# A change to a kernel

A Trainium2 kernel in raw Bass. Each change is traced through the code before it is run; then its result is given, and at the end why.

## The inputs

From the reference program:

~~~python
D_MODEL = 1024
BATCH = 1
SEQ = 128
DEPTH = 1
DEC_BATCH = 1
DEC_SEQ = 1024
PAST_LEN = 128
GRID_W = 64
D_MIX = D_MODEL
N_HEADS_A = 4
HEAD_DIM_A = 64
V_DIM_A = 2 * HEAD_DIM_A
D_ATTN = N_HEADS_A * V_DIM_A
D_RG = D_MIX - D_ATTN
RG_BLOCKS = 8
RG_BLOCK_W = D_RG // RG_BLOCKS
RG_C = 8.0
CONV_W = 4
CONV_PAD_LEFT = 2
D_FF = 2816
N_MOD = 9
D_IN = 3 * D_ATTN + 2 * D_RG
ROPE_BASE = 10000.0
QBLOCK = 128
EPS = 1e-6
kernel_name = 'hymba_diffattn_rglru_macaron_dit_step'
_drawn_inputs = setup_inputs
def setup_inputs(seed: int = 0) -> dict:
    key = jax.random.key(seed)
    ks = jax.random.split(key, 32)
    f32 = jnp.float32
    nrm = lambda kk, shape, s: jax.random.normal(kk, shape, f32) * s
    a0 = jax.random.uniform(ks[24], (DEPTH, 2, D_RG), f32, 0.9, 0.999)
    return {
        'x_prompt': nrm(ks[0], (BATCH, SEQ, D_MODEL), 1.0),
        'x_sample': nrm(ks[1], (DEC_BATCH, DEC_SEQ, D_MODEL), 1.0),
        'cache_attn_k': nrm(ks[2], (DEC_BATCH, DEPTH, PAST_LEN, N_HEADS_A, 2 * HEAD_DIM_A), 1.0),
        'cache_attn_v': nrm(ks[3], (DEC_BATCH, DEPTH, PAST_LEN, N_HEADS_A, V_DIM_A), 1.0),
        'state_rglru': nrm(ks[4], (DEC_BATCH, DEPTH, 2, D_RG), 0.5),
        'c': nrm(ks[5], (DEC_BATCH, D_MODEL), 1.0),
        'c_ctx': nrm(ks[6], (D_MODEL,), 1.0),
        'norm_g': 1.0 + nrm(ks[7], (DEPTH, 3, D_MODEL), 0.01),
        'w_mod': nrm(ks[8], (DEPTH, D_MODEL, N_MOD * D_MODEL), D_MODEL ** -0.5),
        'b_mod': nrm(ks[9], (DEPTH, N_MOD * D_MODEL), 0.01),
        'ffn_w_gate': nrm(ks[10], (DEPTH, 2, D_MODEL, D_FF), D_MODEL ** -0.5),
        'ffn_w_up': nrm(ks[11], (DEPTH, 2, D_MODEL, D_FF), D_MODEL ** -0.5),
        'ffn_w_down': nrm(ks[12], (DEPTH, 2, D_FF, D_MODEL), D_FF ** -0.5),
        'w_in': nrm(ks[13], (DEPTH, D_MODEL, D_IN), D_MODEL ** -0.5),
        'w_out': nrm(ks[14], (DEPTH, D_MIX, D_MODEL), D_MIX ** -0.5),
        'diff_lambda': nrm(ks[15], (DEPTH, 4, HEAD_DIM_A), 0.1),
        'subln_g': 1.0 + nrm(ks[16], (DEPTH, V_DIM_A), 0.01),
        'conv_w': nrm(ks[17], (DEPTH, CONV_W, D_RG), CONV_W ** -0.5),
        'conv_b': nrm(ks[18], (DEPTH, D_RG), 0.01),
        'rg_w_r': nrm(ks[19], (DEPTH, 2, RG_BLOCKS, RG_BLOCK_W, RG_BLOCK_W), RG_BLOCK_W ** -0.5),
        'rg_b_r': nrm(ks[20], (DEPTH, 2, D_RG), 0.01),
        'rg_w_i': nrm(ks[21], (DEPTH, 2, RG_BLOCKS, RG_BLOCK_W, RG_BLOCK_W), RG_BLOCK_W ** -0.5),
        'rg_b_i': nrm(ks[22], (DEPTH, 2, D_RG), 0.01),
        'rg_lambda': jnp.log(a0) - jnp.log1p(-a0),
        'final_g': 1.0 + nrm(ks[23], (D_MODEL,), 0.01),
    }
def setup_inputs(seed=0):
    import zlib
    import numpy as np
    out = dict(_drawn_inputs(seed))
    spreads = {}
    factors = {'cache_attn_k': 36.832,
     'cache_attn_v': 32.208,
     'state_rglru': 13.732,
     'norm_g': 5.923,
     'b_mod': 2.69,
     'subln_g': 200.0,
     'conv_b': 13.313,
     'rg_b_r': 48.387,
     'rg_b_i': 35.796,
     'final_g': 197.181}
    for name, (base, spread) in spreads.items():
        noise = np.random.default_rng([zlib.crc32(name.encode()), seed]).standard_normal(out[name].shape)
        drawn = base * np.exp(spread * noise) if base else spread * noise
        out[name] = __import__('jax').numpy.asarray(drawn.astype(out[name].dtype))
    for name, factor in factors.items():
        out[name] = (out[name] * factor).astype(out[name].dtype)
    return out
~~~

## The kernel

This version passes the check below. Parts that the changes do not touch are left out, as marked.

~~~python
import math
from contextlib import ExitStack
import numpy as np
import concourse.bass as bass
from concourse import mybir
F32 = mybir.dt.float32
F32R = mybir.dt.float32r
ACT = mybir.ActivationFunctionType
ALU = mybir.AluOpType
AX = mybir.AxisListType
P = 128
D = 1024
KT = D // P
CTX = 128
LAT = 1024
T = CTX + LAT
CH = 384
NC = T // CH
FF = 2816
FT = FF // P
NG = FT // 2
NH = 4
DH = 64
RGT = 4
NB_MOD = 18
PRE = NB_MOD - NG
SLOTS = 5
EPS = 1e-6
KEY_TILES = [1] + [9] * 8
GROUP0 = [0] + [1 + 3 * t for t in range(9)]
GROUPS = GROUP0[9]
MIX_ORDER = (4, 5, 6, 7, 0, 1, 2, 3)
LAM_INIT = 0.8 - 0.6 * math.exp(0.0)
KEYS = T + 128
GRID_W = 64
XC = (0, 7)
def chunk(c):
    return slice(c * CH, (c + 1) * CH)
def conds(c):
    if c == 0:
        return [(0, 0, CTX), (1, CTX, CH)]
    return [(1, c * CH, (c + 1) * CH)]
def build(nc, a, out):
    ctx = ExitStack()
    with ctx:
        def sem(name):
            return ctx.enter_context(nc.semaphore(name))
        def sb(name, shape, dt=F32, stack=ctx):
            return stack.enter_context(nc.sbuf_tensor("sb_" + name, shape, dt))
# ... lines 50 to 65 left out
        tmp = sb("tmp", [P, 4, CH])
# ... lines 67 to 90 left out
        wiH = sb("wiH", [P, 2, 1024], F32R, mid)
        wiL = sb("wiL", [P, 2, 1024], F32R, mid)
# ... lines 93 to 97 left out
            cosT = sb("cosT", [P, LAT], F32, s)
            sinT = sb("sinT", [P, LAT], F32, s)
            swp = sb("swp", [P, LAT], F32, s)
# ... lines 101 to 107 left out
            rec = sb("rec", [P, 3, 2], F32, s)
# ... lines 109 to 120 left out
            pr = sb("pr", [P, 2, 2, T], F32, s)
            pTH = sb("pTH", [P, 2, 9, P], F32R, s)
            pTL = sb("pTL", [P, 2, 9, P], F32R, s)
        xd = nc.dram_tensor("x_spilled", [KT, P, T], F32, kind="Internal").ap()
        ps = ctx.enter_context(nc.psum_tensor("ps", [P, 8, 512], F32))
# ... lines 126 to 138 left out
        step = sem("step")
# ... lines 140 to 163 left out
        gate_ev = sem("gate_ev")
        rg_a = sem("rg_a")
        rg_e = sem("rg_e")
        rg_m = sem("rg_m")
        rg_s = sem("rg_s")
        rg_y = sem("rg_y")
        gelu = sem("gelu")
        rg_out = sem("rg_out")
        acst = sem("acst")
        outs = sem("outs")
        lam_p = sem("lam_p")
        lam_e = sem("lam_e")
        roped = sem("roped")
        pp_hi = sem("pp_hi")
        pp_lo = sem("pp_lo")
        s_ready = sem("s_ready")
        mx_ready = sem("mx_ready")
        e_done = sem("e_done")
        pd_ready = sem("pd_ready")
        t_ready = sem("t_ready")
        t_hi = sem("t_hi")
        t_lo = sem("t_lo")
        o_ready = sem("o_ready")
        o_half = sem("o_half")
        o_done = sem("o_done")
        o_ss = sem("o_ss")
        o_sd = sem("o_sd")
        o_nrm = sem("o_nrm")
        ot_ready = sem("ot_ready")
        mix_hi = sem("mix_hi")
        mix_lo = sem("mix_lo")
        xback = sem("xback")
        w_ready = sem("w_ready")
        w_x = sem("w_x")
        y_done = sem("y_done")
        passed = [sem(f'passed{e}') for e in range(2)]
        y_out = sem("y_out")
        gw = tmp[:].rearrange("p a b -> p (a b)")[:, 0:1024]
        SMALLS = ((cin[:], "c"), (bmod[:], "bmod"), (ng[:], "ng"), (fg[:], "fg"), (convw[:], "convw"),
                  (convb[:], "convb"), (gbias[:], "gbias"), (glam[:, 0], "glam"), (h0[:], "h0"),
                  (subg[:], "subg"), (sel[:], "sel"))
        N_SMALL = 16 * len(SMALLS)
        N_ACST = 16 * 6
        FIRST = {"g0": 3, "u0": 4}
        F1 = {"m0": (0, 0), "m1": (1, 0), "m2": (2, 0), "m3": (3, 0), "g1": (4, 0),
              "u1": (0, 1), "d0": (1, 1), "d1": (2, 1), "g0": (3, 1), "u0": (4, 1)}
        F2 = {"g1": (0, 0), "u1": (1, 0), "d0": (2, 0), "d1": (0, 1), "g0": (1, 1), "u0": (2, 1)}
        used_f1 = [0, 0, 0, 1, 1]
        used_in = [2 * NG, 2 * NG, 2 * NG, 2 * NG, 2 * NG]
        used_wo = [used_in[0] + 8, used_in[1] + 8, used_in[2] + 2, used_in[3] + 2, used_in[4]]
        used_f2 = [used_wo[0] + 4, used_wo[1] + 4, used_wo[2]]
        def nth(z, item, i):
            slot, j = (F1, F2)[z][item]
            base = used_f1[slot] if z == 0 else used_f2[slot] + (slot > 0)
            return slot, i * 2 + (base + j)
        def stats_bank(z, c):
            return 4 + c if z == 0 else 7
        def first(z, item):
            if z == 0:
                return FIRST[item], 0
            slot = {"g0": 1, "u0": 2}[item]
            return slot, used_f2[slot]
        blk = ctx.enter_context(nc.Block())
        def alone(eng):
            eng.sem_inc(passed[eng is nc.vector], 1)
        @blk.sync
        def _(sp):
            def load_raw(slot, n, src):
                sp.wait_ge(raw_used[slot], n + 1)
                sp.dma_start(raw[:, slot], src).then_inc(raw_full[slot], 16)
            def ffn_loads(z, i, last):
                if z == 0:
                    for q in range(4):
                        load_raw(*nth(z, f"m{q}", i), a["w_mod"][i + PRE, q])
                load_raw(*nth(z, "g1", i), a["w_gate"][i * 2 + (z * FT + 1)])
                load_raw(*nth(z, "u1", i), a["w_up"][i * 2 + (z * FT + 1)])
                load_raw(*nth(z, "d0", i), a["w_down"][i * 2 + z * FT])
                load_raw(*nth(z, "d1", i), a["w_down"][i * 2 + (z * FT + 1)])
                if not last:
                    load_raw(*nth(z, "g0", i), a["w_gate"][i * 2 + (z * FT + 2)])
                    load_raw(*nth(z, "u0", i), a["w_up"][i * 2 + (z * FT + 2)])
# ... lines 245 to 269 left out
            sp.wait_ge(rg_out, RGT)
            sp.dma_start(out["h"], hout[:]).then_inc(outs, 16)
            for dst, name in ((cosT, "cos"), (sinT, "sin"), (vc, "vc"), (ident, "ident")):
                sp.dma_start(dst[:], a[name]).then_inc(acst, 16)
            sp.dma_start(kc[:], a["kc"].rearrange("h p t -> p h t")).then_inc(acst, 16)
            sp.dma_start(dl[:].rearrange("p a b -> p (a b)"), a["dl"].partition_broadcast(P)).then_inc(acst, 16)
            with sp.Fori(0, 3) as i:
                for f in range(2):
                    load_raw(f, i + (used_in[f] + 5), a["w_in"][i * 2 + (10 + f)])
            sp.wait_ge(v_ev, 18)
            sp.dma_start(out["v"], v[:, 0]).then_inc(outs, 16)
            sp.wait_ge(m_ev, 6 + 16 * NC)
            sp.dma_start(out["k"].rearrange("h p t -> p h t"), x[:, 4:8, 0:CTX]).then_inc(outs, 16)
            load_raw(0, used_wo[0], a["w_out"][0])
            load_raw(1, used_wo[1], a["w_out"][1])
            sp.wait_ge(outs, 48)
            sp.wait_ge(spilled, 16 * KT)
            sp.wait_ge(pp_lo, (NH - 1) * 5 + 3)
            for k in range(KT):
                sp.dma_start(x[:, k], xd[k]).then_inc(xback, 16)
            with sp.Fori(0, 3) as i:
                for f in range(2):
                    load_raw(f, i + (used_wo[f] + 1), a["w_out"][i * 2 + (2 + f)])
            load_raw(*first(1, "g0"), a["w_gate"][FT])
            load_raw(*first(1, "u0"), a["w_up"][FT])
            with sp.Fori(0, NG - 1) as i:
                ffn_loads(1, i, False)
            ffn_loads(1, NG - 1, True)
            for c in range(NC):
                for k in range(KT):
                    sp.wait_ge(y_done, c * KT + k + 1)
                    sp.dma_start(out["y"][k, :, chunk(c)], x[:, k, chunk(c)]).then_inc(y_out, 16)
            sp.wait_ge(y_out, 16 * NC * KT)
        @blk.tensor
        def _(pe):
            for z in range(2):
                pe.sem_inc(ffn[z]["u"], 6)
                pe.sem_inc(ffn[z]["d"], 24)
            def three(o, wH, wL, xH, xL, begin, end):
                pe.matmul(o, wH, xH, start=begin, stop=False)
                pe.matmul(o, wH, xL, start=False, stop=False)
                return pe.matmul(o, wL, xH, start=False, stop=end)
            def stats(z, c, tiles=range(KT)):
                for k in tiles:
                    pe.wait_ge(nrm[z]["sq"], c * KT + k + 1)
                    if k == 0 and c > 0 and z > 0:
                        pe.wait_ge(nrm[z]["sd"], c)
                    pe.matmul(ps[:, stats_bank(z, c), 0:CH], ones[:], tmp[:, k % 2], start=k == 0,
                              stop=k == KT - 1).then_inc(nrm[z]["sq_used"], 1)
            def mod_partial(src, used):
                for kk in range(2):
                    for q in range(4):
                        m = pe.matmul(ps[32 * q:32 * q + 32, 7, :], cs[:, 2 * q + kk, :], src[:, q, kk * 512:(kk + 1) * 512],
                                      start=kk == 0, stop=kk == 1, tile_position=(0, 32 * q))
                        if kk == 1 and q == 3:
                            m.then_inc(mod_prod, 1)
                        elif kk == 1 and used:
                            m.then_inc(raw_used[q], 1)
            def mod_total():
                for n in range(4):
                    m = pe.matmul(ps[:, 7, 2 * n:2 * n + 2], modp[:, n * P:(n + 1) * P], sel[:], start=True, stop=True)
                m.then_inc(mod_sum, 1)
            def mod_block(b):
                if b < PRE:
                    pe.wait_ge(staged[b], 16)
                else:
                    mod_raw_full(b - PRE)
                if b:
                    pe.wait_ge(mod_done, b)
                mod_partial(stage[b] if b < PRE else raw, b >= PRE)
                pe.wait_ge(mod_copy, b + 1)
                mod_total()
            def mod_raw_full(i):
                for q in range(4):
                    slot, n = nth(0, f"m{q}", i)
                    pe.wait_ge(raw_full[slot], n * 16 + 16)
# ... lines 346 to 352 left out
            def ffn_pe(z, i, between=None):
# ... lines 354 to 360 left out
                for f in range(2):
                    for c in range(NC):
                        b = (f * NC + c) % 2
                        o = i * 6 + (f * NC + c)
                        if c == 0:
                            for w in "gu":
                                slot, n = nth(z, f"{w}{f}", i)
                                pe.wait_ge(raw_used[slot], n + 2 if f else n)
                        pe.wait_ge(s["silu"], o + 1)
                        if between is None or f:
# ... lines 371 to 390 left out
                for c in range(NC):
                    pe.wait_ge(s["hidlo"], i * 6 + (6 + c))
                    for t in range(KT):
# ... lines 394 to 398 left out
                        m.then_inc(s["d"], 1)
                        if last and c == 2:
                            stats(2 * z + 1, 1, (t,))
                    if last and c == 1:
                        if z == 0:
                            pe.wait_ge(mod_done, NB_MOD)
                        stats(2 * z + 1, 0)
            def first_mods(c):
                if c < 2:
                    mod_block(4 + 2 * c)
                    mod_block(5 + 2 * c)
            ffn_pe(0, 0, first_mods)
            with pe.Fori(1, NG - 1) as i:
                ffn_pe(0, i)
            ffn_pe(0, NG - 1)
            def in_chunk(e, c, o, slot_n):
                f = e % 2 if isinstance(e, int) else e[1]
                b = o % 6 if isinstance(o, int) else f * NC + c
                pe.wait_ge(raw_used[f], slot_n + 2)
                pe.wait_ge(m_ev, o + 1)
                for k in range(KT):
                    if e in (0, 2):
                        pe.wait_ge(nrm[1]["h"], c * KT + k + 1)
                    m = three(ps[:, b, 0:CH], wiH[:, f, k * P:(k + 1) * P], wiL[:, f, k * P:(k + 1) * P],
                              hH[:, k, chunk(c)], hL[:, k, chunk(c)], k == 0, k == KT - 1)
                m.then_inc(m_ready, 1)
            def gates(j):
                pe.wait_ge(xc_ready, j + 1)
                for n in range(12):
                    c, g = n % NC, n // NC
                    w = slice((j * 4 + g) * DH, (j * 4 + g + 1) * DH)
                    if j * 12 + n >= 2:
                        pe.wait_ge(gate_ev, j * 12 + n - 1)
                    for r in (slice(0, DH), slice(DH, P)):
                        m = pe.matmul(ps[r, 6 + n % 2, 0:CH], gw[r, w], x[r, XC[j % 2], chunk(c)], start=True, stop=True,
                                      tile_position=(r.start, r.start))
                    m.then_inc(gate_ready, 1)
# ... lines 436 to 464 left out
            pe.wait_ge(v_ev, 18)
            with pe.Fori(0, 4) as i:
                for f in range(2):
                    for c in range(NC):
                        in_chunk((i, f), c, i * 6 + (24 + f * NC + c), i + (used_in[f] + 4))
            def scores(q, m):
                k0, k1 = (0, CTX) if q == 0 else (CTX, KEYS)
                r = slice(m * DH, (m + 1) * DH)
                for c in range(-(-(k1 - k0) // CH)):
                    w = min(CH, k1 - k0 - c * CH)
                    kk = slice(k0 + c * CH, k0 + c * CH + w)
                    for j, (A, B) in enumerate(((qH, kH), (qH, kL), (qL, kH))):
                        mm = pe.matmul(ps[:, 3 * m + c, 0:w], A[r, q * P:(q + 1) * P], B[r, kk],
                                       start=j == 0, stop=j == 2, tile_position=(m * DH, 0))
                mm.then_inc(s_ready, 1)
            def group(hd, t, g):
                nk = KEY_TILES[t]
                if 3 * g >= nk:
                    return
                if g == 0:
                    pe.wait_ge(pd_ready, hd * 9 + (t + 1))
                pe.wait_ge(t_lo, hd * GROUPS + (GROUP0[t] + g + 1))
                for k in range(3 * g, min(3 * g + 3, nk)):
                    m = pe.transpose(ps[:, 6, (k % 3) * P:(k % 3 + 1) * P], pr[:, t % 2, 0, k * P:(k + 1) * P],
                                     ident[:])
                m.then_inc(t_ready, 1)
            def values(hd, t):
                nk = KEY_TILES[t]
                pe.wait_ge(t_lo, hd * GROUPS + (GROUP0[t + 1] + 1))
                pe.wait_ge(o_done, hd * 9 + (t + 2))
                for k in range(nk):
                    rhs = vHL[:, 0 if t == 0 else 1 + k].rearrange("p a b -> p (a b)")
                    pe.matmul(ps[:, 7, 0:256], pTH[:, t % 2, k], rhs, start=k == 0, stop=False)
                    m = pe.matmul(ps[:, 7, 0:256], pTL[:, t % 2, k], rhs, start=False, stop=k == nk - 1)
                m.then_inc(o_ready, 1)
            pe.wait_ge(m_ev, 6 + 48)
            pe.wait_ge(acst, N_ACST)
            with pe.Fori(0, NH) as hd:
                pe.wait_ge(pp_lo, hd * 5 + 3)
                for n in range(11):
                    for m in range(2):
                        if n < 9:
                            if n > 0:
                                pe.wait_ge(e_done, hd * 18 + (2 * n + m - 1))
                            scores(n, m)
                        if 0 < n < 10:
# ... lines 511 to 517 left out
            def out_chunk(i, c, between=None):
                for f in range(2):
                    pe.wait_ge(raw_used[f], i + (used_wo[f] + 2))
                    pe.wait_ge(w_x, i * 6 + (c * 2 + f + 1))
                    for n, k in enumerate(MIX_ORDER):
                        m = three(ps[:, f * NC + c, 0:CH], wiH[:, f, k * P:(k + 1) * P], wiL[:, f, k * P:(k + 1) * P],
                                  hH[:, k, chunk(c)], hL[:, k, chunk(c)], n == 0, n == KT - 1)
                        if n == KT - 1:
                            m.then_inc(w_ready, 1)
                        if between is not None:
                            between(f * KT + n)
            for c in range(NC):
                for hd in range(NH):
                    n = c * NH + hd
                    pe.wait_ge(o_nrm, n + 1)
                    if n >= 2:
                        pe.wait_ge(mix_lo, (n - 2) // NH * KT + RGT + (n - 2) % NH + 1)
                    for k in range(3):
                        m = pe.transpose(ps[:, 6 + n % 2, k * P:(k + 1) * P], v[:, c * 3 + k, hd * P:(hd + 1) * P],
# ... lines 537 to 555 left out
        def _(act):
# ... lines 557 to 559 left out
            act.sem_inc(o_ss, 1)
            def cast(dst, slot, n, free=None):
                act.wait_ge(raw_full[slot], n * 16 + 16)
                if free is not None:
                    act.wait_ge(*free)
                act.activation(dst, raw[:, slot], ACT.Copy).then_inc(w_hi, 1)
            def squares(z, c, ready, tiles=range(KT)):
                s = nrm[z]
                for k in tiles:
                    act.wait_ge(*ready(c, k))
                    n = c * KT + k
                    if n >= 2:
                        act.wait_ge(s["sq_used"], n - 1)
                    act.activation(tmp[:, k % 2], x[:, k, chunk(c)], ACT.Square).then_inc(s["sq"], 1)
            def root(z, c):
                s = nrm[z]
                act.wait_ge(s["sq_used"], (c + 1) * KT)
                if c > 0:
                    act.wait_ge(s["h"], c * KT)
                act.activation(rstd[:], ps[:, stats_bank(z, c), 0:CH], ACT.Sqrt, bias=eps[:, 0:1]).then_inc(s["sd"], 1)
            def h_hi(z, c, tiles=range(KT)):
                s = nrm[z]
                for k in tiles:
                    act.wait_ge(s["hf"], c * KT + k + 1)
                    for cond, b, e in conds(c):
                        m = act.activation(hH[:, k, b:e], tmp[:, 2 + k % 2, b - c * CH:e - c * CH], ACT.Identity,
                                           bias=mod[:, 3 * z * KT + k, cond:cond + 1])
                    m.then_inc(s["hi"], 1)
# ... lines 588 to 601 left out
            def mod_evac(b, used):
                act.wait_ge(mod_prod, b + 1)
                if used:
                    act.sem_inc(raw_used[3], 1)
                act.activation(modp[:], ps[:, 7, :], ACT.Copy).then_inc(mod_copy, 1)
            act.wait_ge(smalls, N_SMALL)
            act.wait_ge(cons, 3)
# ... lines 609 to 625 left out
            for b in range(6, PRE + 1):
                mod_evac(b, b == PRE)
            def ffn_act(z, i, last, with_mod=True):
                s = ffn[z]
                def hidden(f, c):
                    o = i * 6 + (f * NC + c)
                    b = (f * NC + c) % 2
                    act.wait_ge(s["g"], o + 1)
                    act.wait_ge(s["prod"], o + 1)
                    act.activation(tmp[:, b], ps[:, b, 0:CH], ACT.Silu).then_inc(s["silu"], 1)
                    act.wait_ge(s["prod"], o + 3)
                    act.wait_ge(s["d"], i * 24 + 8 * (c + 1))
                    act.activation(hidH[:, f, chunk(c)], tmp[:, 2 + b], ACT.Copy).then_inc(s["hidhi"], 1)
                if z == 0 and with_mod:
                    mod_evac(i + PRE, True)
# ... lines 641 to 660 left out
            def in_evac(dst, o):
                act.wait_ge(m_ready, o + 1)
                act.activation(dst, ps[:, o % 6, 0:CH], ACT.Copy).then_inc(m_ev, 1)
            for c in range(NC):
                for f in range(2):
# ... lines 666 to 672 left out
            def v_evac(n):
                act.wait_ge(v_ready, n + 1)
                act.activation(v[:, n % 9, n // 9 * 256:(n // 9 + 1) * 256], ps[:, n % 6, 0:256],
                               ACT.Copy).then_inc(v_ev, 1)
            act.wait_ge(spilled, 16 * KT)
            act.wait_ge(nrm[1]["h"], NC * KT)
            for j in range(RGT):
# ... lines 680 to 693 left out
                def roots(j=j):
                    for d in range(2):
                        act.wait_ge(rg_m, 2 * j + d + 1)
                        act.activation(x[:, 1 + 2 * d], x[:, 1 + 2 * d], ACT.Sqrt).then_inc(rg_s, 1)
# ... lines 698 to 707 left out
                else:
# ... lines 709 to 712 left out
                    for kk in range(2):
                        if j == 2:
                            cast(wiH[:, kk], 2 + kk, used_in[2 + kk] + 1)
                        else:
                            cast(wiH[:, kk], kk, used_in[kk] + 4)
            for j in range(RGT):
                act.activation(xg[:, j], xg[:, j], ACT.Gelu_apprx_tanh).then_inc(gelu, 1)
            act.wait_ge(rg_y, RGT)
            def qk_pair(i, last):
                for f in range(2):
                    for c in range(NC):
                        act.wait_ge(m_ready, i * 6 + (24 + f * NC + c + 1))
                        alone(act)
                        act.activation(x[:, i * 2 + f, chunk(c)], ps[:, f * NC + c, 0:CH], ACT.Copy).then_inc(m_ev, 1)
                    if not last:
                        cast(wiH[:, f], f, i + (used_in[f] + 5))
            with act.Fori(0, 3) as i:
                qk_pair(i, False)
            qk_pair(3, True)
            act.wait_ge(m_ev, 6 + 48)
            act.wait_ge(m_ready, 48)
            for e in range(2):
                cast(wiH[:, e], e, used_wo[e])
            act.wait_ge(acst, N_ACST)
            act.wait_ge(lam_p, 1)
            act.activation(lams[:, 2:4], lams[:, 0:2], ACT.Exp).then_inc(lam_e, 1)
            def p_hi(hd, t, g):
                w = min(3, KEY_TILES[t] - 3 * g)
                if w > 0:
                    act.wait_ge(t_ready, hd * GROUPS + (GROUP0[t] + g + 1))
                    act.activation(pTH[:, t % 2, 3 * g:3 * g + w].rearrange("p k n -> p (k n)"), ps[:, 6, 0:w * P],
                                   ACT.Copy).then_inc(t_hi, 1)
            def exps(hd, n, m):
                act.wait_ge(mx_ready, hd * 18 + (2 * n + m + 1))
                if n == 0:
                    src, dst = ps[:, 3 * m, 0:CTX], pr[:, 0, m, 0:CTX]
                else:
                    src = ps[:, 3 * m:3 * m + 3, 0:CH]
                    dst = pr[:, n % 2, m].rearrange("p (c t) -> p c t", c=NC)
                act.activation(dst, src, ACT.Exp, bias=nmx[:, n % 2, m:m + 1],
                               accum_out=sums[:, n % 3, m:m + 1]).then_inc(e_done, 1)
            def split_qk(hd):
                act.activation(kH[:, 0:T], x[:, hd + 4], ACT.Copy).then_inc(pp_hi, 1)
                act.activation(kH[:, T:KEYS], kc[:, hd], ACT.Copy).then_inc(pp_hi, 1)
                act.activation(qH[:], x[:, hd], ACT.Copy, scale=DH ** -0.5).then_inc(pp_hi, 1)
            def split_v(hd):
                act.activation(vHL[:, 0:9, 0], v[:, :, bass.ds(hd * P, P)], ACT.Copy).then_inc(pp_hi, 1)
                act.activation(vHL[:, 9, 0], vc[:, bass.ds(hd * P, P)], ACT.Copy).then_inc(pp_hi, 1)
            def head(hd, last):
                for n in range(12):
                    for m in range(2):
                        if 0 < n < 10:
                            p_hi(hd, n - 1, m)
                        if n < 9:
                            exps(hd, n, m)
                    if n == 0:
                        split_v(hd)
                    if n == 9 and not last:
                        split_qk(hd + 1)
                    if 2 <= n < 11:
                        t = n - 2
                        act.wait_ge(o_ready, hd * 9 + (t + 1))
                        act.wait_ge(o_done, hd * 9 + (t + 1))
                        act.activation(tmp[:, t % 2, 0:P], ps[:, 7, 0:P], ACT.Copy,
                                       scale=rec[:, t % 3, 0:1]).then_inc(o_half, 1)
                    if 0 < n < 10:
                        p_hi(hd, n - 1, 2)
                    if n >= 3:
                        t = n - 3
                        act.wait_ge(o_done, hd * 9 + (t + 3))
                        act.wait_ge(o_ss, hd * 9 + (t + 1))
                        alone(act)
                        act.activation(tmp[:, 2, 0:P], v[:, t, bass.ds(hd * P, P)], ACT.Square,
                                       accum_out=ss[:, hd, t:t + 1]).then_inc(o_ss, 1)
            act.wait_ge(roped, KT)
            split_qk(0)
            with act.Fori(0, NH - 1) as hd:
                head(hd, False)
            head(NH - 1, True)
            act.wait_ge(o_ss, 1 + NH * 9)
            act.activation(ss[:], ss[:], ACT.Sqrt, bias=eps[:, 0:1], scale=1.0 / P).then_inc(o_sd, 1)
            for c in range(NC):
                for k in MIX_ORDER:
                    if k < NH:
                        n = c * NH + k
                        act.wait_ge(ot_ready, n + 1)
                        act.activation(hH[:, k, chunk(c)], ps[:, 6 + n % 2, 0:CH], ACT.Copy,
                                       scale=subg[:, 0:1]).then_inc(mix_hi, 1)
                    else:
                        act.activation(hH[:, k, chunk(c)], xr[:, k - 4, chunk(c)], ACT.Copy).then_inc(mix_hi, 1)
            with act.Fori(0, 3) as i:
                for f in range(2):
                    cast(wiH[:, f], f, i + (used_wo[f] + 1), (w_ready, i * 6 + (5 + f)))
            act.wait_ge(mix_lo, NC * KT)
            for j, w in enumerate(("g0", "u0")):
                cast(guH[0][:, j].rearrange("p k n -> p (k n)"), *first(1, w))
            norm(2, lambda c, k: (w_x, 6 + 18 + 2 * c + (k - 5 if k > 5 else 0)))
            with act.Fori(0, NG - 1) as i:
                ffn_act(1, i, False)
            ffn_act(1, NG - 1, True)
            norm(3, lambda c, k: (ffn[1]["x"], 3 + (NG - 1) * 24 + c * KT + k + 1))
        @blk.vector
        def _(dve):
            chain = [0]
            def link(ins):
                chain[0] += 1
                ins.then_inc(step, 1)
                dve.wait_ge(step, chain[0])
            def lo(dst, slot, n, hi, count):
                dve.wait_ge(w_hi, count)
                dve.tensor_tensor(dst, raw[:, slot], hi.bitcast(F32), ALU.subtract).then_inc(raw_used[slot], 1)
            def flat(w):
                return w.rearrange("p k n -> p (k n)")
            for s in range(SLOTS):
# ... lines 827 to 859 left out
            def mod_add(b):
                dve.wait_ge(mod_sum, b + 1)
                at = slice(4 * b, 4 * b + 4) if isinstance(b, int) else bass.ds(b * 4, 4)
                dve.tensor_tensor(mod[:, at], ps[:, 7, 0:8].rearrange("p (n c) -> p n c", c=2), bmod[:, at],
                                  ALU.add).then_inc(mod_done, 1)
            def scale_of(z):
                s = mod[:, (3 * z + 1) * KT:(3 * z + 2) * KT]
                link(dve.scalar_tensor_tensor(s, s, 1.0, ng[:, z], ALU.add, ALU.mult))
            def gate_of(z):
                s = mod[:, (3 * z + 2) * KT:(3 * z + 3) * KT]
                link(dve.tensor_scalar(s, s, 0.5, None, ALU.mult))
# ... lines 871 to 874 left out
                def part(k, b, e):
                    return tmp[:, 2 + k % 2, b - c * CH:e - c * CH]
                def lo_part(k):
                    dve.wait_ge(s["hi"], c * KT + k + 1)
                    for cond, b, e in conds(c):
                        m = dve.scalar_tensor_tensor(hL[:, k, b:e], part(k, b, e), mod[:, 3 * z * KT + k, cond:cond + 1],
                                                     hH[:, k, b:e].bitcast(F32), ALU.add, ALU.subtract)
                    m.then_inc(s["h"], 1)
# ... lines 883 to 897 left out
            def final(c, between=None):
                dve.wait_ge(nrm[3]["sd"], c + 1)
                link(dve.reciprocal(rstd[:], rstd[:]))
                for k in range(KT):
                    xt = x[:, k, chunk(c)]
                    dve.scalar_tensor_tensor(xt, xt, fg[:, k:k + 1], rstd[:], ALU.mult, ALU.mult).then_inc(y_done, 1)
                    if between is not None:
                        between(k)
                dve.wait_ge(y_done, (c + 1) * KT)
                dve.sem_inc(nrm[3]["h"], KT)
# ... lines 908 to 923 left out
            gate_of(0)
            def ffn_dve(z, i, last, w0, with_mod=True):
                s = ffn[z]
                gate = (3 * 2 * z + 2) * KT
                def hidden(f, c):
                    o = i * 6 + (f * NC + c)
                    b = (f * NC + c) % 2
                    dve.wait_ge(s["silu"], o + 3)
                    dve.wait_ge(s["hidlo"], o + 1)
                    dve.wait_ge(s["u"], o + 7)
                    dve.tensor_tensor(tmp[:, 2 + b], ps[:, 2 + b, 0:CH], tmp[:, b], ALU.mult).then_inc(s["prod"], 1)
                    dve.wait_ge(s["hidhi"], o + 1)
                    dve.tensor_tensor(hidL[:, f, chunk(c)], tmp[:, 2 + b], hidH[:, f, chunk(c)].bitcast(F32),
                                      ALU.subtract).then_inc(s["hidlo"], 1)
                def weights(dst_lo, dst_hi, item, j):
                    slot, n = nth(z, item, i)
                    lo(dst_lo, slot, n, dst_hi, i * 6 + (w0 + j))
                def add(c, t):
                    dve.wait_ge(s["d"], i * 24 + (c * KT + t + 25))
                    for cond, b, e in conds(c):
                        m = dve.scalar_tensor_tensor(x[:, t, b:e], ps[:, 4 + (c * KT + t) % 3, b - c * CH:e - c * CH],
                                                     mod[:, gate + t, cond:cond + 1], x[:, t, b:e],
                                                     ALU.mult, ALU.add)
                    m.then_inc(s["x"], 1)
# ... lines 948 to 984 left out
            def conv(j):
                xc = x[:, XC[j % 2]]
                dve.wait_ge(m_ev, 12 if j < 2 else 6 + 3 * (j + 1))
                link(dve.tensor_scalar(xc, xr[:, j], convw[:, j, 2:3], convb[:, j:j + 1], ALU.mult, ALU.add))
                for tap, off in ((0, -2), (1, -1), (3, 1)):
                    for b, end in ((0, CTX), (CTX, T)):
                        lo_t, hi_t = max(b, b - off), min(end, end - off)
                        link(dve.scalar_tensor_tensor(xc[:, lo_t:hi_t], xr[:, j, lo_t + off:hi_t + off],
                                                      convw[:, j, tap:tap + 1], xc[:, lo_t:hi_t], ALU.mult, ALU.add))
                dve.sem_inc(xc_ready, 1)
# ... lines 995 to 1000 left out
            for j in range(RGT):
# ... lines 1002 to 1013 left out
                for d in range(2):
# ... lines 1015 to 1017 left out
                    for b, end, init in ((0, CTX, 0.0), (CTX, T, h0[:, j, d:d + 1])):
                        s = slice(b, end) if d == 0 else slice(end - 1, b - 1 if b else None, -1)
                        link(dve.tensor_tensor_scan(x[:, 1 + 2 * d, s], x[:, 5 + d, s], x[:, 2 + 2 * d, s], init,
                                                    ALU.mult, ALU.add))
                    last_t = CTX - 1 if d == 0 else 0
                    link(dve.tensor_copy(hout[:, j, d:d + 1], x[:, 1 + 2 * d, last_t:last_t + 1]))
                dve.tensor_tensor(xr[:, j], x[:, 1], x[:, 3], ALU.add).then_inc(rg_y, 1)
                for kk in range(2):
                    lo(wiL[:, kk], kk if j in (0, 3) else 2 + kk, None, wiH[:, kk], whi_in + 7 + 2 * j + kk)
            for j in range(RGT):
                dve.wait_ge(gelu, j + 1)
                dve.wait_ge(rg_y, j + 1)
                dve.tensor_tensor(xr[:, j], xr[:, j], xg[:, j], ALU.mult).then_inc(rg_out, 1)
            dve.wait_ge(acst, N_ACST)
            for j in range(2):
                link(dve.tensor_tensor(dl[:, 2 * j], dl[:, 2 * j], dl[:, 2 * j + 1], ALU.mult))
                link(dve.tensor_reduce(lams[:, j:j + 1], dl[:, 2 * j], AX.X, ALU.add))
            dve.sem_inc(lam_p, 1)
            swap = [(p + 16) % 32 for p in range(32)]
            for e in range(KT):
                if e < 6:
                    lo(wiL[:, e % 2], e % 2, None, wiH[:, e % 2], whi_in + 15 + e)
                dve.wait_ge(m_ev, 6 + 24 + 3 * (e + 1))
                xt = x[:, e, CTX:T]
                link(dve.stream_shuffle(swp[:], xt, swap))
                link(dve.tensor_tensor(xt, xt, cosT[:], ALU.mult))
                link(dve.tensor_tensor(swp[:], swp[:], sinT[:], ALU.mult))
                link(dve.tensor_tensor(xt, xt, swp[:], ALU.add))
            dve.sem_inc(roped, KT)
            whi_wo = whi_in + 20
            for e in range(2):
                lo(wiL[:, e], e, None, wiH[:, e], whi_wo + e + 1)
            dve.wait_ge(lam_e, 1)
            link(dve.tensor_tensor(nlam[:], lams[:, 3:4], lams[:, 2:3], ALU.subtract))
            link(dve.tensor_scalar(nlam[:], nlam[:], -LAM_INIT, None, ALU.add))
            chain0 = chain[0]
            STEPS = 36
            def split_qk(hd):
                for j, (dst, src, hi) in enumerate((
                        (kL[:, 0:T], x[:, hd + 4], kH[:, 0:T]), (kL[:, T:KEYS], kc[:, hd], kH[:, T:KEYS]),
                        (qL[:], x[:, hd], qH[:]))):
                    dve.wait_ge(pp_hi, hd * 5 + (j + 1))
                    if j == 2:
                        m = dve.scalar_tensor_tensor(dst, src, DH ** -0.5, hi.bitcast(F32), ALU.mult, ALU.subtract)
                    else:
                        m = dve.tensor_tensor(dst, src, hi.bitcast(F32), ALU.subtract)
                    m.then_inc(pp_lo, 1)
            def head(hd, last):
                k_in = [0]
                def hlink(ins):
                    k_in[0] += 1
                    ins.then_inc(step, 1)
                    dve.wait_ge(step, hd * STEPS + (chain0 + k_in[0]))
                def maxima(n, m):
                    dve.wait_ge(s_ready, hd * 18 + (2 * n + m + 1))
                    src = ps[:, 3 * m, 0:CTX] if n == 0 else ps[:, 3 * m:3 * m + 3, 0:CH]
                    hlink(dve.tensor_reduce(mx[:, n % 2, m:m + 1], src, AX.X if n == 0 else AX.XY, ALU.max))
                    dve.tensor_scalar(nmx[:, n % 2, m:m + 1], mx[:, n % 2, m:m + 1], -1.0, None,
                                      ALU.mult).then_inc(mx_ready, 1)
                def p_lo(t, g):
                    w = min(3, KEY_TILES[t] - 3 * g)
                    if w > 0:
                        dve.wait_ge(t_hi, hd * GROUPS + (GROUP0[t] + g + 1))
                        at_k = slice(3 * g, 3 * g + w)
                        dve.tensor_tensor(flat(pTL[:, t % 2, at_k]), ps[:, 6, 0:w * P],
                                          flat(pTH[:, t % 2, at_k]).bitcast(F32), ALU.subtract).then_inc(t_lo, 1)
                def difference(t):
                    w = CTX if t == 0 else T
                    r = t % 3
                    dve.wait_ge(e_done, hd * 18 + (2 * t + 2))
                    hlink(dve.reciprocal(rec[:, r], sums[:, r]))
                    hlink(dve.scalar_tensor_tensor(coef[:, r:r + 1], sums[:, r, 0:1], nlam[:, 0:1],
                                                   rec[:, r, 1:2], ALU.mult, ALU.mult))
                    dve.scalar_tensor_tensor(pr[:, t % 2, 0, 0:w], pr[:, t % 2, 1, 0:w], coef[:, r:r + 1],
                                             pr[:, t % 2, 0, 0:w], ALU.mult, ALU.add).then_inc(pd_ready, 1)
                at = bass.ds(hd * P, P)
                def split_v():
                    for j, (dst, src, hi) in enumerate((
                            (vHL[:, 0:9, 1], v[:, :, at], vHL[:, 0:9, 0]), (vHL[:, 9, 1], vc[:, at], vHL[:, 9, 0]))):
                        dve.wait_ge(pp_hi, hd * 5 + (j + 4))
                        dve.tensor_tensor(dst, src, hi.bitcast(F32), ALU.subtract).then_inc(pp_lo, 1)
                for n in range(11):
                    for m in range(2):
                        if n < 9:
                            maxima(n, m)
                        if 0 < n < 10:
                            p_lo(n - 1, m)
                    if n < 9:
                        difference(n)
                    if n == 0:
                        split_v()
                    if n == 9 and not last:
                        split_qk(hd + 1)
                    if n >= 2:
                        t = n - 2
                        dve.wait_ge(o_half, hd * 9 + (t + 1))
                        dve.scalar_tensor_tensor(v[:, t, at], ps[:, 7, P:2 * P], rec[:, t % 3, 0:1], tmp[:, t % 2, 0:P],
                                                 ALU.mult, ALU.add).then_inc(o_done, 1)
                    if 0 < n < 10:
                        p_lo(n - 1, 2)
                assert k_in[0] == STEPS, k_in
            split_qk(0)
            with dve.Fori(0, NH - 1) as hd:
                head(hd, False)
            head(NH - 1, True)
            chain[0] += NH * STEPS
            dve.wait_ge(o_sd, 1)
            link(dve.reciprocal(ss[:], ss[:]))
            def sub_norm(c):
                for hd in range(NH):
                    for t in range(3 * c, 3 * c + 3):
                        o = v[:, t, hd * P:(hd + 1) * P]
                        m = dve.tensor_scalar(o, o, ss[:, hd, t:t + 1], None, ALU.mult)
                    m.then_inc(o_nrm, 1)
            sub_norm(0)
            for c in range(NC):
                for j, k in enumerate(MIX_ORDER):
                    dve.wait_ge(mix_hi, c * KT + j + 1)
                    hi = hH[:, k, chunk(c)].bitcast(F32)
                    if k < NH:
                        m = dve.scalar_tensor_tensor(hL[:, k, chunk(c)], ps[:, 6 + (c * NH + k) % 2, 0:CH], subg[:, 0:1], hi,
                                                     ALU.mult, ALU.subtract)
                    else:
                        m = dve.tensor_tensor(hL[:, k, chunk(c)], xr[:, k - 4, chunk(c)], hi, ALU.subtract)
                    m.then_inc(mix_lo, 1)
                    if j == RGT - 1 and c + 1 < NC:
                        sub_norm(c + 1)
            def w_add(i, c, f):
                dve.wait_ge(w_ready, i * 6 + (2 * c + f + 1))
                for cond, b, e in conds(c):
                    xt = x[:, i * 2 + f, b:e]
                    m = dve.scalar_tensor_tensor(xt, ps[:, f * NC + c, b - c * CH:e - c * CH],
                                                 mod[:, i * 2 + (5 * KT + f), cond:cond + 1], xt, ALU.mult, ALU.add)
                m.then_inc(w_x, 1)
# ... lines 1152 to 1172 left out
def program(nc, shapes):
    a = {name: nc.dram_tensor("in_" + name, list(shape), F32, kind="ExternalInput").ap() for name, shape in shapes.items()}
    out = {name: nc.dram_tensor("out_" + name, list(shape), F32, kind="ExternalOutput").ap()
           for name, shape in (("y", (KT, P, T)), ("k", (NH, P, P)), ("v", (P, 512)), ("h", (P, RGT, 2)))}
    return build(nc, a, out)
def rope_tables():
    n = DH // 4
    inv = (np.float32(10000.0) ** (-np.arange(n, dtype=np.float32) / np.float32(n))).astype(np.float32)
    tok = np.arange(LAT)
    pos = np.stack([tok // GRID_W, tok % GRID_W]).astype(np.float32)
    p = np.arange(P)
    ang = pos[(p % DH) // (DH // 2)] * inv[p % n][:, None]
    sign = np.where(p % (2 * n) < n, -1.0, 1.0).astype(np.float32)[:, None]
    return np.cos(ang).astype(np.float32), (np.sin(ang) * sign).astype(np.float32)
# ... lines 1187 to 1191 left out
    def cols(w, n):
        r, m = w.shape
        return w.reshape(r // P, P, m // n, n).transpose(2, 1, 0, 3)
# ... lines 1195 to 1242 left out
~~~

## The check

Each version is built for the chip and then run in the instruction-level simulator with its race detector on. The run must end, and the outputs must be finite and agree with the reference within bounds. A version can fail by a data race, a semaphore race, a deadlock, NaN or inf, wrong values, a read of memory that it has not written, or a refusal by the build. The simulator fills memory that was never written with NaN and refuses most reads of bytes that still belong to an earlier tile. The race detector takes semaphore waits and drains, with what follows from them, as order. Queue order serves between TensorE's matmuls and transposes, except in the row-tile case below; on another engine it does not order a compute instruction's write after an earlier compute instruction's read, whatever the distance. It also counts as data races, when nothing orders them, two engines on one PSUM bank and 32-partition quadrant, reads included; two matmuls from different row tiles of one tiling mode into one bank and quadrant; and two Pool instructions in which different Q7 cores both read or both write the same 16 partitions, the cores being counted from each operand's start partition. A wait on an engine's compute instruction covers its earlier compute instructions. Most reads of SBUF or PSUM bytes last written under another tensor's name are refused, padding included.

## Change 1, to the kernel above

~~~diff
--- before.py
+++ after.py
@@ -173,7 +173,9 @@
         outs = sem("outs")
         lam_p = sem("lam_p")
         lam_e = sem("lam_e")
+        swapped = sem("swapped")
         roped = sem("roped")
+        last_rope = sem("last_rope")
         pp_hi = sem("pp_hi")
         pp_lo = sem("pp_lo")
         s_ready = sem("s_ready")
@@ -198,6 +200,7 @@
         y_done = sem("y_done")
         passed = [sem(f'passed{e}') for e in range(2)]
         y_out = sem("y_out")
+        t_out = (ps[:, 6, 0:CH].rearrange("p (k n) -> p k n", k=3), ps[:, 0:3, CH:512], ps[:, 3:6, CH:512])
         gw = tmp[:].rearrange("p a b -> p (a b)")[:, 0:1024]
         SMALLS = ((cin[:], "c"), (bmod[:], "bmod"), (ng[:], "ng"), (fg[:], "fg"), (convw[:], "convw"),
                   (convb[:], "convb"), (gbias[:], "gbias"), (glam[:, 0], "glam"), (h0[:], "h0"),
@@ -300,6 +303,15 @@
                     sp.wait_ge(y_done, c * KT + k + 1)
                     sp.dma_start(out["y"][k, :, chunk(c)], x[:, k, chunk(c)]).then_inc(y_out, 16)
             sp.wait_ge(y_out, 16 * NC * KT)
+        @blk.gpsimd
+        def _(pool):
+            xt = x[:, KT - 1, CTX:T]
+            pool.wait_ge(acst, N_ACST)
+            pool.wait_ge(swapped, 1)
+            pool.tensor_tensor(xt, xt, cosT[:], ALU.mult).then_inc(last_rope, 1)
+            pool.tensor_tensor(swp[:], swp[:], sinT[:], ALU.mult).then_inc(last_rope, 1)
+            pool.wait_ge(last_rope, 2)
+            pool.tensor_tensor(xt, xt, swp[:], ALU.add).then_inc(last_rope, 1)
         @blk.tensor
         def _(pe):
             for z in range(2):
@@ -417,7 +429,7 @@
                 pe.wait_ge(raw_used[f], slot_n + 2)
                 pe.wait_ge(m_ev, o + 1)
                 for k in range(KT):
-                    if e in (0, 2):
+                    if e == 0:
                         pe.wait_ge(nrm[1]["h"], c * KT + k + 1)
                     m = three(ps[:, b, 0:CH], wiH[:, f, k * P:(k + 1) * P], wiL[:, f, k * P:(k + 1) * P],
                               hH[:, k, chunk(c)], hL[:, k, chunk(c)], k == 0, k == KT - 1)
@@ -483,19 +495,20 @@
                     return
                 if g == 0:
                     pe.wait_ge(pd_ready, hd * 9 + (t + 1))
-                pe.wait_ge(t_lo, hd * GROUPS + (GROUP0[t] + g + 1))
+                pe.wait_ge(t_lo, hd * GROUPS + 1 + (GROUP0[t - 1] + min(g, KEY_TILES[t - 1] // 3) + 1 if t else 0))
                 for k in range(3 * g, min(3 * g + 3, nk)):
-                    m = pe.transpose(ps[:, 6, (k % 3) * P:(k % 3 + 1) * P], pr[:, t % 2, 0, k * P:(k + 1) * P],
+                    m = pe.transpose(t_out[g][:, k % 3], pr[:, t % 2, 0, k * P:(k + 1) * P],
                                      ident[:])
                 m.then_inc(t_ready, 1)
             def values(hd, t):
                 nk = KEY_TILES[t]
+                o = ps[:, 7, t % 2 * 256:t % 2 * 256 + 256]
                 pe.wait_ge(t_lo, hd * GROUPS + (GROUP0[t + 1] + 1))
-                pe.wait_ge(o_done, hd * 9 + (t + 2))
+                pe.wait_ge(o_done, hd * 9 + (t + 1 if t > 1 else 2))
                 for k in range(nk):
                     rhs = vHL[:, 0 if t == 0 else 1 + k].rearrange("p a b -> p (a b)")
-                    pe.matmul(ps[:, 7, 0:256], pTH[:, t % 2, k], rhs, start=k == 0, stop=False)
-                    m = pe.matmul(ps[:, 7, 0:256], pTL[:, t % 2, k], rhs, start=False, stop=k == nk - 1)
+                    pe.matmul(o, pTH[:, t % 2, k], rhs, start=k == 0, stop=False)
+                    m = pe.matmul(o, pTL[:, t % 2, k], rhs, start=False, stop=k == nk - 1)
                 m.then_inc(o_ready, 1)
             pe.wait_ge(m_ev, 6 + 48)
             pe.wait_ge(acst, N_ACST)
@@ -731,8 +744,6 @@
             qk_pair(3, True)
             act.wait_ge(m_ev, 6 + 48)
             act.wait_ge(m_ready, 48)
-            for e in range(2):
-                cast(wiH[:, e], e, used_wo[e])
             act.wait_ge(acst, N_ACST)
             act.wait_ge(lam_p, 1)
             act.activation(lams[:, 2:4], lams[:, 0:2], ACT.Exp).then_inc(lam_e, 1)
@@ -740,8 +751,7 @@
                 w = min(3, KEY_TILES[t] - 3 * g)
                 if w > 0:
                     act.wait_ge(t_ready, hd * GROUPS + (GROUP0[t] + g + 1))
-                    act.activation(pTH[:, t % 2, 3 * g:3 * g + w].rearrange("p k n -> p (k n)"), ps[:, 6, 0:w * P],
-                                   ACT.Copy).then_inc(t_hi, 1)
+                    act.activation(pTH[:, t % 2, 3 * g:3 * g + w], t_out[g][:, 0:w], ACT.Copy).then_inc(t_hi, 1)
             def exps(hd, n, m):
                 act.wait_ge(mx_ready, hd * 18 + (2 * n + m + 1))
                 if n == 0:
@@ -767,13 +777,17 @@
                             exps(hd, n, m)
                     if n == 0:
                         split_v(hd)
-                    if n == 9 and not last:
-                        split_qk(hd + 1)
+                    if n == 9:
+                        if last:
+                            for e in range(2):
+                                cast(wiH[:, e], e, used_wo[e])
+                        else:
+                            split_qk(hd + 1)
                     if 2 <= n < 11:
                         t = n - 2
                         act.wait_ge(o_ready, hd * 9 + (t + 1))
                         act.wait_ge(o_done, hd * 9 + (t + 1))
-                        act.activation(tmp[:, t % 2, 0:P], ps[:, 7, 0:P], ACT.Copy,
+                        act.activation(tmp[:, t % 2, 0:P], ps[:, 7, t % 2 * 256:t % 2 * 256 + P], ACT.Copy,
                                        scale=rec[:, t % 3, 0:1]).then_inc(o_half, 1)
                     if 0 < n < 10:
                         p_hi(hd, n - 1, 2)
@@ -784,10 +798,12 @@
                         alone(act)
                         act.activation(tmp[:, 2, 0:P], v[:, t, bass.ds(hd * P, P)], ACT.Square,
                                        accum_out=ss[:, hd, t:t + 1]).then_inc(o_ss, 1)
-            act.wait_ge(roped, KT)
+            act.wait_ge(roped, 1)
             split_qk(0)
-            with act.Fori(0, NH - 1) as hd:
+            with act.Fori(0, NH - 2) as hd:
                 head(hd, False)
+            act.wait_ge(last_rope, 3)
+            head(NH - 2, False)
             head(NH - 1, True)
             act.wait_ge(o_ss, 1 + NH * 9)
             act.activation(ss[:], ss[:], ACT.Sqrt, bias=eps[:, 0:1], scale=1.0 / P).then_inc(o_sd, 1)
@@ -1039,14 +1055,15 @@
                     lo(wiL[:, e % 2], e % 2, None, wiH[:, e % 2], whi_in + 15 + e)
                 dve.wait_ge(m_ev, 6 + 24 + 3 * (e + 1))
                 xt = x[:, e, CTX:T]
+                if e == KT - 1:
+                    dve.stream_shuffle(swp[:], xt, swap).then_inc(swapped, 1)
+                    break
                 link(dve.stream_shuffle(swp[:], xt, swap))
                 link(dve.tensor_tensor(xt, xt, cosT[:], ALU.mult))
                 link(dve.tensor_tensor(swp[:], swp[:], sinT[:], ALU.mult))
                 link(dve.tensor_tensor(xt, xt, swp[:], ALU.add))
-            dve.sem_inc(roped, KT)
+            dve.sem_inc(roped, 1)
             whi_wo = whi_in + 20
-            for e in range(2):
-                lo(wiL[:, e], e, None, wiH[:, e], whi_wo + e + 1)
             dve.wait_ge(lam_e, 1)
             link(dve.tensor_tensor(nlam[:], lams[:, 3:4], lams[:, 2:3], ALU.subtract))
             link(dve.tensor_scalar(nlam[:], nlam[:], -LAM_INIT, None, ALU.add))
@@ -1079,8 +1096,8 @@
                     if w > 0:
                         dve.wait_ge(t_hi, hd * GROUPS + (GROUP0[t] + g + 1))
                         at_k = slice(3 * g, 3 * g + w)
-                        dve.tensor_tensor(flat(pTL[:, t % 2, at_k]), ps[:, 6, 0:w * P],
-                                          flat(pTH[:, t % 2, at_k]).bitcast(F32), ALU.subtract).then_inc(t_lo, 1)
+                        dve.tensor_tensor(pTL[:, t % 2, at_k], t_out[g][:, 0:w],
+                                          pTH[:, t % 2, at_k].bitcast(F32), ALU.subtract).then_inc(t_lo, 1)
                 def difference(t):
                     w = CTX if t == 0 else T
                     r = t % 3
@@ -1106,19 +1123,25 @@
                         difference(n)
                     if n == 0:
                         split_v()
-                    if n == 9 and not last:
-                        split_qk(hd + 1)
+                    if n == 9:
+                        if last:
+                            for e in range(2):
+                                lo(wiL[:, e], e, None, wiH[:, e], whi_wo + e + 1)
+                        else:
+                            split_qk(hd + 1)
                     if n >= 2:
                         t = n - 2
                         dve.wait_ge(o_half, hd * 9 + (t + 1))
-                        dve.scalar_tensor_tensor(v[:, t, at], ps[:, 7, P:2 * P], rec[:, t % 3, 0:1], tmp[:, t % 2, 0:P],
+                        dve.scalar_tensor_tensor(v[:, t, at], ps[:, 7, t % 2 * 256 + P:t % 2 * 256 + 256], rec[:, t % 3, 0:1], tmp[:, t % 2, 0:P],
                                                  ALU.mult, ALU.add).then_inc(o_done, 1)
                     if 0 < n < 10:
                         p_lo(n - 1, 2)
                 assert k_in[0] == STEPS, k_in
             split_qk(0)
-            with dve.Fori(0, NH - 1) as hd:
+            with dve.Fori(0, NH - 2) as hd:
                 head(hd, False)
+            dve.wait_ge(last_rope, 3)
+            head(NH - 2, False)
             head(NH - 1, True)
             chain[0] += NH * STEPS
             dve.wait_ge(o_sd, 1)
~~~

### Trace

1. The hunks in order.
- Semaphores `swapped` and `last_rope` are added.
- `t_out` places transpose group 0 in bank 6 columns 0:384, group 1 in banks 0-2 columns 384:512, and group 2 in banks 3-5 columns 384:512.
- A new Pool block ropes `x[:, 7, 128:1152]` with `cosT`, `sinT` and `swp`.
- `in_chunk` waits for `h` only at e == 0.
- `group` takes a new `t_lo` threshold and writes `t_out[g]`. `values` alternates halves of bank 7 and waits for a smaller `o_done`.
- ACT moves the two `w_out` casts into the last head at n == 9. `p_hi` reads `t_out`, the copy reads the bank 7 half, `roped` is awaited at 1, and head 2 is peeled behind `last_rope`.
- DVE stops the rope at e == 7 after the shuffle, moves the two `lo` calls, makes `p_lo` read `t_out`, reads the bank 7 half, and peels head 2.

2. Pool rope. Are its inputs ready? `wait_ge(acst, N_ACST)` covers `cosT` and `sinT`. `swapped` follows the shuffle on DVE, which itself follows `wait_ge(m_ev, 6 + 24 + 24)` and the linked add of e = 6. The first two Pool products touch different tensors, and the third waits `last_rope` 2. All operands are SBUF, so Pool may use them. Each partition's data stays on its own core.

3. Readers of `x[:, 7]`. `split_qk(hd + 1)` reads `x[:, hd + 5]`. Heads 0 and 1 in the shortened loop therefore reach k tiles 5 and 6. Head 2 splits tile 7, and both ACT and DVE wait `last_rope` 3 before it. SP reloads x only after `pp_lo` reaches 18, which DVE posts after the same wait. The output of `k` reads columns 0:128, which Pool does not write. `roped` now gets one increment and ACT waits for 1. This closes.

4. `in_chunk` at e = 0 waits for every `h` through 24 on the same PE queue, so e = 2 has nothing further to wait for. This closes.

5. Moved `w_out` split. `w_hi` increments keep their order: the two casts are still the next after the last `w_in` cast, so `whi_wo + e + 1` still matches. ACT has passed `m_ready` 48, so `wiH` has no reader left in the input projection. DVE's `lo` waits on those later casts, which carries that order to `wiL`. SP's later slot loads only wait longer. The DVE `lo` does not need anything later on DVE, so no cycle appears.

6. Bank 7. The square's wait `o_done >= hd*9 + t + 3` implies that the counter starts at 2. The old `values(t)` wait thus meant tile t-1 consumed. The new one for t > 1, `t + 1`, means only tile t-2. Can PE then write bank 7 while ACT or DVE reads the other half for tile t-1? `values(t)` also waits `t_lo >= GROUP0[t+1] + 1`, that is, `p_lo(t, 2)`. DVE issues that at n = t+1, after its `o_done` instruction for tile n-2 = t-1, and a wait covers the earlier ones on that engine. DVE had waited `o_half` for the ACT read. The bank is quiet, and this suspicion closes.

7. The new `t_lo` threshold. With a start value of 1, implied by `GROUP0[t + 1] + 1` in `values`, group (t, g) for t ≥ 2 waits 1 + GROUP0[t-1] + g + 1, meaning `p_lo(t-1, g)` is done. Previously it waited for the group just before it. For t = 1, `min(g, 1 // 3)` is 0, so the threshold is 2: `p_lo(0, 0)` is done. For t = 0 it is the start value plus earlier heads. The buffer bytes themselves are protected from the preceding tile in the same place.

8. Who else uses banks 0-2? `scores(n, 0)` writes columns 0:384 of banks 0, 1 and 2. `maxima(n, 0)` on DVE and `exps(n, 0)` on ACT read `ps[:, 0:3, 0:CH]`. Column disjointness does not help: the Trainium skill's PSUM page says two engines in one bank and quadrant collide, and different columns still collide. The question is what orders group 1's transposes with those reads.

9. Lines 511-517 with the PE calls of `group` and `values` are left out. The printed guard `if 0 < n < 10:` after `scores(n, m)`, matched with `p_hi(hd, n - 1, m)` and `p_lo(n - 1, m)`, points to `group(hd, n - 1, m)`. Take hd = 0, n = 2.
- `scores(2, 0)` waits `e_done` 3, writes banks 0-2 and posts `s_ready` 5.
- `group(0, 1, 0)` waits `pd_ready` 2 (`difference(1)`) and `t_lo` 2, then writes bank 6.
- `scores(2, 1)` waits `e_done` 4, meaning `exps(1, 1)`, and writes banks 3-5.
- `group(0, 1, 1)` waits `t_lo` 2, already met, and transposes into banks 0-2 columns 384:512.

10. Meanwhile DVE gets `s_ready` 5 and runs `maxima(2, 0)` over banks 0-2, 1152 columns. ACT then gets `mx_ready` 5 and runs `exps(2, 0)` over the same banks, posting `e_done` 5. PE holds only `e_done` 4, `pd_ready` 2 and `t_lo` 2. `difference(1)` precedes `maxima(2, 0)` on DVE, and `p_lo(0, 0)` is earlier still. No chain runs from `maxima(2, 0)` or `exps(2, 0)` to the transposes. All 128 partitions are involved, so all quadrants match.

11. Did the old form have this hazard? All groups went to bank 6, which scores never used, and banks 0-2 carried only scores. The hazard is new.

12. Middle trip, n = 5: `group(4, 1)` waits for `p_lo(3, 1)`, issued in DVE trip 4, and scores has waited only for `exps(4, 1)`. `maxima(5, 0)` and `exps(5, 0)` are again uncovered. At n = 9 there are no scores or exps, so that particular pair vanishes. Group 2 in banks 3-5 has the same relation to `maxima(n, 1)` and `exps(n, 1)`.

13. The reverse direction: ACT issues `p_hi(n-1, 1)` after `exps(n, 0)`, and DVE issues `p_lo(n-1, 1)` later still, both reading banks 0-2. `scores(n+1, 0)` waits only `e_done` for `exps(n, 0)`. If `values` runs for tile n-2, as its consumers do, that wait is too early also. This second pair depends on the hidden placement, but the first is exposed by the printed waits.

14. Weighing. Pool rope, moved weights and bank 7 close. The transposes into banks 0-2 and 3-5 share banks with unfinished score reads on DVE and ACT, first at tile 1 of head 0. The bytes do not overlap, so values need not be wrong, and no wait cycle was found. The forecast is a data race by PSUM bank conflict.

Verdict before the run: it fails with a data race (chance of passing: 6 in 100).

### Result

The version failed with a data race.

~~~text
PsumBankConflict: PSUM bank conflict (core 0): PE WRITE(ps) and the earlier DVE READ(ps) both use PSUM bank 0, partitions 0-31, and nothing orders them: the earlier instruction is DVE instruction #908 and engine PE is only synchronized with DVE instructions through #907.
Prior Instruction I-9662 : DVE TensorReduce wait:S[s_ready]>=R[DVE_tmp_9659] out=[dt.float32@sb_mx_set:[[4, 128], [1, 1]]] in=[dt.float32@ps_set:[[4096, 128], [512, 3], [1, 384]]] op=AluOpType.max axis=AxisListType.XY  update:S[step]++1
Current Instruction I-3746 :  PE Matmult wait:S[t_lo]>=R[PE_tmp_3727] out=[dt.float32@ps_set+384:[[4096, 128], [1, 128]]] in=[dt.float32@sb_ident_set:[[128, 128], [1, 128]], dt.float32@sb_pr_set+2688:[[4608, 128], [1, 128]]] start_tensor_calc=True stop_tensor_calc=True is_transpose=True tile_size=(128, 128) tile_position=(0, 0) 
~~~

## Trying a fix

Steps 9 and 10 found it: DVE #908 is a `maxima(n, 0)` read, and the PE write at `ps_set+384` is group 1's first transpose of tile 1. `group` must await the matching `exps`; step 13's reverse pair needs `scores` to await `p_lo`. Banks 3-5 likewise.

~~~diff
--- before.py
+++ after.py
@@ -497,4 +497,6 @@
                     pe.wait_ge(pd_ready, hd * 9 + (t + 1))
                 pe.wait_ge(t_lo, hd * GROUPS + 1 + (GROUP0[t - 1] + min(g, KEY_TILES[t - 1] // 3) + 1 if t else 0))
+                if g > 0:
+                    pe.wait_ge(e_done, hd * 18 + min(2 * t + 2 + g, 18))
                 for k in range(3 * g, min(3 * g + 3, nk)):
                     m = pe.transpose(t_out[g][:, k % 3], pr[:, t % 2, 0, k * P:(k + 1) * P],
@@ -520,4 +522,5 @@
                             if n > 0:
                                 pe.wait_ge(e_done, hd * 18 + (2 * n + m - 1))
+                            pe.wait_ge(t_lo, hd * GROUPS + (GROUP0[n - 2] + m + 3 if n > 2 else 1))
                             scores(n, m)
                         if 0 < n < 10:
~~~

The `e_done` count for `exps(t + 1, g - 1)`, capped at 18, covers both score reads before a transpose. The new `t_lo` count covers `p_lo(n - 2, m + 1)` and, through `t_hi`, `p_hi`, before scores return to those banks. Both producers need only earlier PE work if group 2 likely sits at the end of the trip. A different hidden placement could deadlock, and a later fault may have been masked; a pass is still the likelier outcome. Chance of passing: 84 in 100.

The patched version failed with a data race.

~~~text
RaceCondition: Single-core race (core 0)
WRITE(sb_v) without proper synchronization with prior op READ(sb_v) that updates outs to 32, but this WRITE only waited on outs >= 16. The prior op is SDMA packets on HWDGE queue of SP (qSPDynamicHW) engines 0,1,2,3,4,5,6,7,8,9,10,11,12,13,14,15 (#172 on engine 0).
Prior Instruction I-238 :  SP DMACopy wait:S[v_ev]>=18 out=[dt.float32@out_v_set:[[512, 128], [1, 512]]] in=[dt.float32@sb_v_set:[[4608, 128], [1, 512]]] queue=qSPDynamicHW mode=Copy oob_is_err=True cce_op=AluOpType.bypass single_packet=False ant_dge_precooked=True  update:S[outs]+=16
[cut]
~~~

### A second try, on top of the first

The bank conflict no longer shows; another fault of the change does. The message, cut after the prior instruction, says that a write of `sb_v` holds only `outs` 16, while I-238, the DMA from `v[:, 0]` to `out["v"]`, brings `outs` to 32. DVE's `o_done` instruction overwrites `v[:, t, at]` from head 0 on. Before the change DVE first ran the `w_out` `lo` calls, behind ACT's casts and `raw_full`. SP issues those loads after the output DMA, and in one ring a later packet's write follows an earlier one's read. Moving casts and `lo` calls to the last head dropped that order. DVE must wait itself, for all 48: the `k` DMA shares `outs`, so 32 could be reached with its increments. The moved split can stay.

~~~diff
--- before.py
+++ after.py
@@ -1067,4 +1067,5 @@
                 link(dve.tensor_tensor(xt, xt, swp[:], ALU.add))
             dve.sem_inc(roped, 1)
+            dve.wait_ge(outs, 48)
             whi_wo = whi_in + 20
             dve.wait_ge(lam_e, 1)
~~~

`outs` 48 means that the `h`, `v` and `k` output DMAs have all landed, so every later DVE write of `v` is ordered. SP reaches these DMAs after `v_ev`, `m_ev` 54 and `raw_used` counts that DVE posts in the rope loop; none needs a later DVE instruction, so no cycle forms. The risk is another order that the moved `w_out` casts supplied, or a fault in the later heads that the race hid. Chance of passing: 84 in 100.

The patched version passed the check.

The run confirms that the waits order both reported pairs. No run had one hunk of the first try without the other, so none showed that the `t_lo` wait before `scores` was needed, and the patched version was not run on a chip. It is a cure: groups 1 and 2 wait for `exps`, later scores for `p_lo`, and each of these waits keeps two engines out of one bank. Group 2's placement was a guess. "DVE must wait itself" is too strong: an `outs` 48 wait on ACT before its first `o_half` would also reach DVE.

## Why change 1 failed

The deciding rule is one bank and one quadrant for two engines, whatever the columns. The check states it, and the Trainium skill's PSUM page measured it. Before the change every transpose group went to bank 6, which scores never used.

The second fault has its own rule. A compute instruction may overwrite a DMA's source only once the DMA's read is known to be over, and an earlier value of a shared semaphore does not show that. The removed order was sound but indirect: one ring orders a later packet's write after an earlier packet's read, and DVE waited for such a later load. No DVE wait named the output DMA itself.

A chip would be harmed by the first fault whenever the accesses overlap in time: the page reports `PSUM_COLLISION`, status 1004 and mostly wrong data for the reader.

The trace in hindsight. The forecast was right, by the message's cause. Steps 8 to 10 decided it: column disjointness was rejected, and the waits for tile 1 were counted as `e_done` 4, `pd_ready` 2 and `t_lo` 2. These steps hold.

The ACT pair in step 10 and step 13's reverse pair were not shown by a message; the patched version orders both. Call placement rests on left-out lines. The first message confirms a group 1 transpose unordered with the reduce, but not step 13.

Steps 5 and 14 closed the moved weights without asking what else the removed DVE waits ordered. The first try's run showed what that missed: the store of `v[:, 0]` had lost its order with the first write of those bytes. The trace did not foresee this race, which the bank conflict had hidden.

To carry over. When a change puts PSUM output in unused columns of a bank that other engines use, check that waits order the accesses of every two engines to each bank and 32-partition quadrant, in both directions, since disjoint columns give no protection. When it moves a wait later or removes one, check which other accesses, a DMA's read included, that wait had ordered.
